# A change to a kernel

A Trainium2 kernel in raw Bass. Each change is traced through the code before it is run; then its result is given, and at the end why.

## The inputs

From the reference program:

~~~python
D_MODEL = 1024
BATCH = 1
SEQ = 128
DEPTH = 2
DEC_BATCH = 1
DEC_SEQ = 512
PAST_LEN = 128
GRID_W = 64
HGRN_HEADS = 8
HGRN_DK = 128
HGRN_DV = 128
HGRN_WIDTH = HGRN_HEADS * HGRN_DK
HGRN_CHUNK = 64
ATTN_HEADS = 16
KV_HEADS = 4
HEAD_DIM = 64
ATTN_WIDTH = ATTN_HEADS * HEAD_DIM
KV_WIDTH = KV_HEADS * HEAD_DIM
Q_BLOCK = 128
ATTN_SCALE = HEAD_DIM ** -0.5
ROPE_THETA = 10000.0
PEER_HEADS = 8
PEER_KEY_DIM = 256
PEER_HALF = PEER_KEY_DIM // 2
N_KEYS = 128
N_EXPERTS = N_KEYS * N_KEYS
PEER_TOPK = 16
PEER_BLOCK = 128
DEEPNORM_ALPHA = (2 * DEPTH) ** 0.25
DEEPNORM_BETA = (8 * DEPTH) ** -0.25
EPS = 1e-6
IN_SIZES = (HGRN_WIDTH, HGRN_WIDTH, HGRN_WIDTH, HGRN_WIDTH, HGRN_WIDTH, ATTN_WIDTH, KV_WIDTH, KV_WIDTH, D_MODEL, D_MODEL)
IN_COLS = sum(IN_SIZES)
IN_OFFSETS = tuple(np.cumsum(IN_SIZES)[:-1].tolist())
kernel_name = 'hybrid_hgrn2_gqa_peer_diffusion_step'
_drawn_inputs = setup_inputs
def setup_inputs(seed: int = 0) -> dict:
    key = jax.random.key(seed)
    ks = jax.random.split(key, 26)
    def nrm(k, shape, s):
        return jax.random.normal(k, shape, jnp.float32) * s
    D = D_MODEL
    return {
        'x_prompt': nrm(ks[0], (BATCH, SEQ, D), 1.0),
        'x_sample': nrm(ks[1], (DEC_BATCH, DEC_SEQ, D), 1.0),
        'cache_attn_k': nrm(ks[2], (DEC_BATCH, DEPTH, PAST_LEN, KV_HEADS, HEAD_DIM), 1.0),
        'cache_attn_v': nrm(ks[3], (DEC_BATCH, DEPTH, PAST_LEN, KV_HEADS, HEAD_DIM), 1.0),
        'state_hgrn': nrm(ks[4], (DEC_BATCH, DEPTH, 2, HGRN_HEADS, HGRN_DK, HGRN_DV), 0.5),
        'c': nrm(ks[5], (DEC_BATCH, D), 1.0),
        'c_ctx': nrm(ks[6], (D,), 1.0),
        'w_mod': nrm(ks[7], (DEPTH, D, 6 * D), 0.5 * D ** -0.5),
        'b_mod': nrm(ks[8], (DEPTH, 6 * D), 0.02),
        'w_in': nrm(ks[9], (DEPTH, D, IN_COLS), D ** -0.5),
        'hgrn_lb_logits': nrm(ks[10], (2, DEPTH, HGRN_WIDTH), 0.1),
        'hgrn_norm_g': 1.0 + nrm(ks[11], (DEPTH, HGRN_DV), 0.02),
        'q_norm_g': 1.0 + nrm(ks[12], (DEPTH, HEAD_DIM), 0.02),
        'k_norm_g': 1.0 + nrm(ks[13], (DEPTH, HEAD_DIM), 0.02),
        'w_branch_rec': nrm(ks[14], (DEPTH, HGRN_WIDTH, D), HGRN_WIDTH ** -0.5),
        'w_branch_att': nrm(ks[15], (DEPTH, ATTN_WIDTH, D), ATTN_WIDTH ** -0.5),
        'w_out': nrm(ks[16], (DEPTH, D, D), DEEPNORM_BETA * D ** -0.5),
        'ln1_g': 1.0 + nrm(ks[17], (DEPTH, D), 0.02),
        'ln1_b': nrm(ks[18], (DEPTH, D), 0.02),
        'ln2_g': 1.0 + nrm(ks[19], (DEPTH, D), 0.02),
        'ln2_b': nrm(ks[20], (DEPTH, D), 0.02),
        'peer_w_query': nrm(ks[21], (DEPTH, D, PEER_HEADS * PEER_KEY_DIM), D ** -0.5),
        'peer_sub_keys': nrm(ks[22], (DEPTH, PEER_HEADS, 2, N_KEYS, PEER_HALF), PEER_HALF ** -0.5),
        'peer_u': nrm(ks[23], (DEPTH, N_EXPERTS, D), D ** -0.5),
        'peer_v': nrm(ks[24], (DEPTH, N_EXPERTS, D), DEEPNORM_BETA),
    }
def setup_inputs(seed=0):
    import zlib
    import numpy as np
    out = dict(_drawn_inputs(seed))
    spreads = {}
    factors = {'cache_attn_k': 8.0,
     'cache_attn_v': 8.0,
     'state_hgrn': 8.0,
     'hgrn_norm_g': 8.0,
     'q_norm_g': 8.0,
     'k_norm_g': 7.553}
    for name, (base, spread) in spreads.items():
        noise = np.random.default_rng([zlib.crc32(name.encode()), seed]).standard_normal(out[name].shape)
        drawn = base * np.exp(spread * noise) if base else spread * noise
        out[name] = __import__('jax').numpy.asarray(drawn.astype(out[name].dtype))
    for name, factor in factors.items():
        out[name] = (out[name] * factor).astype(out[name].dtype)
    return out
~~~

## The kernel

This version passes the check below. Parts that the changes do not touch are left out, as marked.

~~~python
from contextlib import ExitStack
import numpy as np
import concourse.bass as bass
from concourse import mybir
F32 = mybir.dt.float32
U32 = mybir.dt.uint32
U8 = mybir.dt.uint8
ALU = mybir.AluOpType
ACT = mybir.ActivationFunctionType
AX = mybir.AxisListType
P = 128
DEPTH = 2
D = 1024
KD = D // P
NT = 5
T = NT * P
LAT = T - P
HALF = T // 2
HEADS = 8
KV = 4
HD = 64
QH = 16
# ... lines 23 to 29 left out
CB = 512
ALPHA = float((2 * DEPTH) ** 0.25)
EPS = 1e-6
SCALE = HD ** -0.5
# ... lines 34 to 36 left out
ROWS = 8
# ... lines 38 to 46 left out
def build(nc, ins, outs):
    with ExitStack() as ctx:
        def sb(name, shape, dt=F32):
            return ctx.enter_context(nc.sbuf_tensor(name, shape, dt))
        def sem(name):
            return ctx.enter_context(nc.semaphore(name))
        x = sb("x", [P, NT, D])
        ring = sb("ring", [P, 2, KD, CB])
        ident = sb("ident", [P, P])
        cos = sb("cos", [P, NT - 1, 32])
        sin = sb("sin", [P, NT - 1, 32])
# ... lines 58 to 60 left out
        bmod = sb("bmod", [P, DEPTH, 48])
        modv = sb("modv", [P, 48, 2])
        cond = sb("cond", [P, KD, 2])
        rows_g = sb("rows_g", [P, DEPTH, P + 2 * HD])
# ... lines 65 to 67 left out
        small = sb("small", [P, 256])
        layer_base = sb("layer_base", [P, 1])
        hT = sb("hT", [P, KD, T])
        late = sb("late", [P, 8192])
        arena = sb("arena", [P, 23552])
        banks = ctx.enter_context(nc.psum_tensor("banks", [P, 8, 512], F32))
        def pair(b, n=T):
            return banks[:, b:b + 2, :].rearrange("p a n -> p (a n)")[:, 0:n]
        def halves(b):
            return banks[:, b:b + 2, 0:HALF]
        class Region:
            def __init__(self, base, at=0):
                self.base, self.at = base, at
            def take(self, n):
                self.at += n
                assert self.at <= self.base.shape[1], (self.at, self.base.shape)
# ... lines 84 to 89 stand in the diff
        hq, hv, hk0, hk1, ksum, sc = (reg.take(T) for _ in range(6))
        hk = [hk0, hk1]
        sig = [reg.take(T) for _ in range(2)]
        gl = [r3(reg.take(NT * 129), 129) for _ in range(2)]
        pre = [r3(reg.take(NT * 129), 129) for _ in range(2)]
        E = [reg.take(T) for _ in range(2)]
        X = [reg.take(T) for _ in range(2)]
        qdec = [reg.take(T) for _ in range(2)]
        reg2 = Region(late)
        kdT = [reg2.take(T) for _ in range(2)]
        S = [r3(reg2.take(4 * P), P) for _ in range(2)]
        hnew = r3(reg2.take(2 * P), P)
        o1 = reg2.take(T)
        osq = reg2.take(T)
        tot = r3(reg2.take(2 * NT), NT)
        oattT = r3(arena[:, 0:5120], T)
        reg = Region(arena, 10240)
        qkv = r3(reg.take(NT * 1536), 1536)
# ... lines 108 to 121 stand in the diff
        sgB = [reg.take(HALF) for _ in range(2)]
        y1 = reg.take(HALF)
        y2 = reg.take(HALF)
# ... lines 125 to 134 left out
        reg = Region(late, 6144)
# ... lines 136 to 150 left out
        w_free = [sem(f"w_free{s}") for s in range(2)]
        bank_free = [sem(f"bank_free{b}") for b in range(8)]
        to_act = [sem(f"to_act{b}") for b in range(8)]
# ... lines 154 to 159 stand in the diff
        v_ready, ksum_ready, tot_ready = sem("v_ready"), sem("ksum_ready"), sem("tot_ready")
        dif_ready = [sem(f"dif_ready{b}") for b in range(2)]
        exp_ready = [sem(f"exp_ready{b}") for b in range(2)]
        e_free = [sem(f"e_free{b}") for b in range(2)]
        x_ready = [sem(f"x_ready{b}") for b in range(2)]
        kdt_ready, sc_ready, state_ready = sem("kdt_ready"), sem("sc_ready"), sem("state_ready")
        hnew_ready, hnew_sent = sem("hnew_ready"), sem("hnew_sent")
# ... lines 167 to 180 stand in the diff
        var_ready, std_ready = sem("var_ready"), sem("std_ready")
# ... lines 182 to 187 left out
        row_free = [sem(f"row_free{j}") for j in range(ROWS)]
        dots_ready, gelu_ready, wv_ready = sem("dots_ready"), sem("gelu_ready"), sem("wv_ready")
        acc_zero, acc_seen, acc_done = sem("acc_zero"), sem("acc_seen"), sem("acc_done")
        acc_free = sem("acc_free")
# ... lines 192 to 208 left out
        def _(sp):
            with sp.Fori(0, DEPTH * NB // 2) as i:
                for s in range(2):
                    sp.wait_ge(w_free[s], 1)
                    sp.sem_inc(w_free[s], -1)
# ... lines 214 to 219 left out
                         ).then_inc(stored, 16)
# ... lines 221 to 228 stand in the diff
            nc.gpsimd.memset(layer_base[:], 0.0)
            pool.wait_ge(init, INIT)
            with pool.Fori(0, DEPTH) as l:
# ... lines 232 to 237 left out
                with pool.Fori(0, HEADS) as h:
                    pool.wait_ge(pre_ready, 2)
                    pool.sem_inc(pre_ready, -2)
                    for n, (d, s) in enumerate(units):
# ... lines 242 to 244 left out
                        pool.wait_ge(e_free[n % 2], 1)
                        pool.sem_inc(e_free[n % 2], -1)
# ... lines 247 to 250 left out
                    for n, (d, to_end) in enumerate([(0, 0), (0, 1), (1, 1), (1, 0)]):
                        base = pre[d][:, :, 1 - d:129 - d]
                        ref = pre[d][:, :, 128 * to_end:128 * to_end + 1].to_broadcast([P, NT, P])
                        pool.wait_ge(e_free[n % 2], 1)
                        pool.sem_inc(e_free[n % 2], -1)
                        nc.gpsimd.tensor_tensor(r3(E[n % 2], P), base, ref, ALU.subtract
                                                ).then_inc(dif_ready[n % 2], 1)
# ... lines 258 to 269 stand in the diff
                pool.wait_ge(sk_arrived, 1)
                pool.sem_inc(sk_arrived, -1)
                nc.gpsimd.tensor_copy(skT, ring[:, B_SK % 2].rearrange("p k (a n) -> p (k a) n", n=NKEYS)[:, 0:16])
                pool.drain().then_inc(sk_ready, 1)
                pool.drain().then_inc(w_free[B_SK % 2], 1)
                phase_barrier(pool, "pool")
                with pool.Fori(0, NT) as t:
                    pool.wait_ge(idx_ready, 1)
                    pool.sem_inc(idx_ready, -1)
                    for table in ("peer_u", "peer_v"):
                        with pool.Fori(0, SLOTS // ROWS) as i:
                            for r in range(0, ROWS, STAGED):
                                for j in range(r, r + STAGED):
                                    pool.wait_ge(row_free[j], 1)
                                    pool.sem_inc(row_free[j], -1)
# ... lines 285 to 298 left out
        def _(act):
# ... lines 300 to 314 left out
            def square_root(n):
                act.wait_ge(var_ready, 1)
                act.sem_inc(var_ready, -1)
                nc.scalar.activation(small[:, 0:n], small[:, 0:n], ACT.Sqrt).then_inc(std_ready, 1)
            with act.Fori(0, DEPTH) as l:
                phase_barrier(act, "act")
                for k in range(KD):
# ... lines 322 to 324 left out
                    nc.scalar.activation(hT[:, k, 0:P], banks[:, b, 0:P], ACT.Identity,
                                         bias=modv[:, SH1 * 8 + k, 0:1], scale=modv[:, SC1 * 8 + k, 0:1]
# ... lines 327 to 337 left out
                with act.Fori(0, HEADS) as h:
# ... lines 339 to 345 left out
                    for d in range(2):
# ... lines 347 to 349 left out
                        nc.scalar.activation(hk[d].rearrange("p (a n) -> p a n", a=2), halves(b), ACT.Sigmoid,
                                             scale=-1.0).then_inc(kneg_ready, 1)
# ... lines 352 to 357 left out
                    for d in range(2):
                        c = bass.ds((l * 2 + d) * HEADS + h, 1)
                        nc.scalar.activation(gl[d][:, :, 1:129], r3(sig[d], P), ACT.Ln,
                                             bias=lbf[:, c], scale=omlb[:, c]).then_inc(log_ready, 1)
# ... lines 362 to 383 left out
                    for d in range(2):
                        act.dma_start(outs[4][bass.ds((l * 2 + d) * HEADS + h, 1)].rearrange("a p n -> p (a n)"),
                                      hnew[:, d, :]).then_inc(hnew_sent, 16)
                    act.wait_ge(to_act[4], 1)
                    act.sem_inc(to_act[4], -1)
                    nc.scalar.activation(osq, pair(4), ACT.Square).then_inc(osq_ready, 1)
# ... lines 390 to 395 left out
                act.dma_start(kpast, ins["cache_k"][bass.ds(l, 1)].rearrange("a p n -> p (a n)")).then_inc(past_full, 16)
                act.dma_start(vpast, ins["cache_v"][bass.ds(l, 1)].rearrange("a p n -> p (a n)")).then_inc(past_full, 16)
                for g in range(3 * NT):
                    b = g % 8
                    c = (1024, 0, 512)[g // NT]
# ... lines 401 to 410 stand in the diff
                for kp in range(2):
                    act.wait_ge(to_act[2 * kp], 1)
# ... lines 413 to 457 stand in the diff
                with act.Fori(0, KD):
                    for f in range(2):
                        act.wait_ge(sg_free[f], 1)
                        act.sem_inc(sg_free[f], -1)
# ... lines 462 to 501 left out
                def peer_act(t, more):
# ... lines 503 to 512 left out
                    for first, count, mine in ((0, TURNS_A, ALL_ROWS), (TURNS_A, TURNS - TURNS_A, PE_ROWS)):
                        with act.Fori(0, count) as i:
                            for n, j in enumerate(mine):
                                act.wait_ge(diag_used, 1)
                                act.sem_inc(diag_used, -1)
                                nc.scalar.activation(diag[n % DIAGS], ident[:], ACT.Copy,
                                                     scale=wv[:, bass.ds((i + first) * ROWS + j, 1)]
# ... lines 520 to 531 left out
        def _(pe):
# ... lines 533 to 547 left out
            def at(b, t):
                return banks[:, b + t // 4, t % 4 * P:(t % 4 + 1) * P]
# ... lines 550 to 558 left out
            with pe.Fori(0, DEPTH) as l:
                with pe.Fori(0, B_GATE // 2):
                    for s in range(2):
                        pe.wait_ge(w_full[s], 16)
# ... lines 563 to 574 stand in the diff
                    pe.wait_ge(bank_free[4 + b], 1)
                    pe.sem_inc(bank_free[4 + b], -1)
                    nc.tensor.transpose(banks[:, 4 + b, 0:P], x[:, 0, k * P:(k + 1) * P], ident[:]
# ... lines 578 to 582 left out
                    last.then_inc(to_dve[b], 1)
# ... lines 584 to 665 left out
                for g in range(3 * NT):
# ... lines 667 to 671 left out
                    if g % NT == NT - 1:
# ... lines 673 to 680 stand in the diff
                    for t in range(NT + 1):
                        src = qkv[:, t, 1024 + kp * P:1024 + (kp + 1) * P] if t < NT else kpast[:, kp * P:(kp + 1) * P]
                        last = nc.tensor.transpose(at(2 * kp, t), src, ident[:])
# ... lines 684 to 746 stand in the diff
                        s = (B_MIX + n) % 2
                        pe.wait_ge(w_full[s], 16)
                        pe.sem_inc(w_full[s], -16)
                        for f in range(2):
                            for c, rhs in enumerate([hT, hT, orecT, oattT]):
# ... lines 752 to 758 left out
                                last.then_inc((to_act if c < 2 else to_dve)[b], 1)
                        pe.drain().then_inc(w_free[s], 1)
# ... lines 761 to 817 left out
                with pe.Fori(0, NT) as t:
# ... lines 819 to 843 left out
                    pe.drain().then_inc(acc_free, 1)
# ... lines 845 to 847 left out
        def _(dve):
# ... lines 849 to 851 left out
            m = r3(small[:, 0:16], 8)
            V.tensor_tensor(m, z[0], z[1], ALU.max)
# ... lines 854 to 859 stand in the diff
            V.tensor_copy(masks[:].rearrange("p n i -> p (n i)"), arena[:, 0:(2 * NL + 1) * P])
# ... lines 861 to 868 left out
            V.tensor_scalar(lbf[:, 16:32], lbf[:, 16:32], LOG_FLOOR, None, ALU.add).then_inc(lb_ready, 1)
            dve.drain()
            def inverse_root(n):
                dve.drain().then_inc(var_ready, 1)
                dve.wait_ge(std_ready, 1)
                dve.sem_inc(std_ready, -1)
                V.reciprocal(small[:, 0:n], small[:, 0:n])
                dve.drain()
# ... lines 877 to 913 left out
            with dve.Fori(0, DEPTH) as l:
                with dve.Fori(0, B_GATE // 2) as i:
# ... lines 916 to 925 stand in the diff
                                    1.0, None, ALU.add)
                phase_barrier(dve, "dve")
                for k in range(KD):
                    b = k % 4
                    dve.wait_ge(to_dve[b], 1)
                    dve.sem_inc(to_dve[b], -1)
                    V.tensor_scalar(hT[:, k, P:T], banks[:, b, :], modv[:, SC1 * 8 + k, 1:2],
                                    modv[:, SH1 * 8 + k, 1:2], ALU.mult, ALU.add).then_inc(bank_free[b], 1)
                phase_barrier(dve, "dve")
                phase_barrier(dve, "dve")
                with dve.Fori(0, HEADS) as h:
# ... lines 937 to 1001 left out
                    V.tensor_tensor(r3(o1, P), r3(pair(4), P), small[:, 0:NT].unsqueeze(2).to_broadcast([P, NT, P]),
                                    ALU.mult).then_inc(bank_free[4], 1)
                    dve.drain()
                    V.tensor_tensor(r3(o1, P), r3(o1, P), rows_g[:, bass.ds(l, 1), 0:P].to_broadcast([P, NT, P]),
                                    ALU.mult)
                    dve.drain()
# ... lines 1008 to 1067 stand in the diff
                        dve.wait_ge(sg_ready[f], 1)
                        dve.sem_inc(sg_ready[f], -1)
                        dve.wait_ge(to_dve[4 * f + 2], 1)
                        dve.sem_inc(to_dve[4 * f + 2], -1)
                        V.tensor_tensor(y1, banks[:, 4 * f + 2, 0:HALF], sgA[f], ALU.mult
                                        ).then_inc(bank_free[4 * f + 2], 1)
                        dve.wait_ge(to_dve[4 * f + 3], 1)
                        dve.sem_inc(to_dve[4 * f + 3], -1)
                        V.tensor_tensor(y2, banks[:, 4 * f + 3, 0:HALF], sgB[f], ALU.mult
                                        ).then_inc(bank_free[4 * f + 3], 1)
                        dve.drain().then_inc(sg_free[f], 1)
# ... lines 1079 to 1145 left out
                def peer_dve(t, more):
                    ht = h2[:, bass.ds(t, 1), :].rearrange("p a n -> p (a n)")
                    with dve.Fori(0, TURNS) as i:
                        for j in range(ROWS):
                            dve.wait_ge(row_full[j], (((l * NT + t) * 2) * TURNS + i + 1) * 16)
                            V.scalar_tensor_tensor(grow[j], grow[j], 1.0, ht, ALU.mult, ALU.mult,
                                                   accum_out=av[:, bass.ds(i * ROWS + j, 1)]
# ... lines 1153 to 1206 left out
def rotary_tables():
# ... lines 1208 to 1210 left out
    return [np.ascontiguousarray(f(ang).astype(np.float32).reshape(NT - 1, P, 32).transpose(1, 0, 2))
            for f in (np.cos, np.sin)]
def layout(inputs):
    a = {k: np.asarray(v) for k, v in inputs.items()}
# ... lines 1215 to 1221 stand in the diff
    def block(w):
        return w.reshape(KD, P, CB).transpose(1, 0, 2).reshape(P, KD * CB)
# ... lines 1224 to 1238 left out
    cos, sin = rotary_tables()
# ... lines 1240 to 1273 left out
~~~

## The check

Each version is built for the chip and then run in the instruction-level simulator with its race detector on. The run must end, and the outputs must be finite and agree with the reference within bounds. A version can fail by a data race, a semaphore race, a deadlock, NaN or inf, wrong values, a read of memory that it has not written, or a refusal by the build. The simulator fills memory that was never written with NaN and refuses most reads of bytes that still belong to an earlier tile. The race detector takes semaphore waits and drains, with what follows from them, as order. Queue order serves between TensorE's matmuls and transposes, except in the row-tile case below; on another engine it does not order a compute instruction's write after an earlier compute instruction's read, whatever the distance. It also counts as data races, when nothing orders them, two engines on one PSUM bank and 32-partition quadrant, reads included; two matmuls from different row tiles of one tiling mode into one bank and quadrant; and two Pool instructions in which different Q7 cores both read or both write the same 16 partitions, the cores being counted from each operand's start partition. A wait on an engine's compute instruction covers its earlier compute instructions. Most reads of SBUF or PSUM bytes last written under another tensor's name are refused, padding included.

## Change 1, to the kernel above

~~~diff
--- before.py
+++ after.py
@@ -84,6 +84,7 @@
                 return self.base[:, self.at - n:self.at]
         def r3(ap, b):
             return ap.rearrange("p (a b) -> p a b", b=b)
+        modrows = arena[0:2, 0:6 * D]
         sgate = r3(arena[:, 0:5120], D)
         orecT = r3(arena[:, 5120:10240], T)
         reg = Region(arena, 10240)
@@ -108,14 +109,16 @@
         KT = r3(reg.take(2 * 768), 768)
         kpast = reg.take(256)
         vpast = reg.take(256)
-        qstage = r3(reg.take(T), P)
-        qTs = reg.take(T)
+        qTs = [reg.take(T) for _ in range(2)]
         pr = [reg.take(T) for _ in range(2)]
-        PTc = [reg.take(P) for _ in range(2)]
         reg2 = Region(late)
-        PT = [r3(reg2.take(NT * LAT), LAT) for _ in range(2)]
-        nt1 = reg2.take(1280)
-        nt2 = reg2.take(1280)
+        PT = [r3(reg2.take(T), P) for _ in range(2)]
+        onorm = reg2.take(T)
+        qstage = [r3(reg2.take(T), P) for _ in range(2)]
+        nt1 = reg2.take(NT * CB)
+        nt2 = arena[:, 0:NT * CB]
+        low = [small[:, 128 + 10 * b:138 + 10 * b] for b in range(2)]
+        psum = [small[:, 148 + 10 * b:158 + 10 * b] for b in range(2)]
         yT = r3(arena[:, 10240:15360], T)
         reg = Region(arena, 15360)
         sgA = [reg.take(HALF) for _ in range(2)]
@@ -154,6 +157,7 @@
         to_dve = [sem(f"to_dve{b}") for b in range(8)]
         left = {e: sem(f"left_{e}") for e in ("pe", "act", "dve")}
         enter = {e: sem(f"enter_{e}") for e in ("pe", "act", "dve")}
+        modrows_ready = sem("modrows_ready")
         heads_set = sem("heads_set")
         s0_full = sem("s0_full")
         kneg_ready, log_ready, pre_ready = sem("kneg_ready"), sem("log_ready"), sem("pre_ready")
@@ -167,14 +171,14 @@
         osq_ready, ms_ready, rms_ready = sem("osq_ready"), sem("ms_ready"), sem("rms_ready")
         o1_ready = sem("o1_ready")
         qkv_ready, past_full = sem("qkv_ready"), sem("past_full")
-        qkn_pool, qkn_pe, qkn_act = sem("qkn_pool"), sem("qkn_pe"), sem("qkn_act")
+        qkn_pool, kn_pe, kn_act = sem("qkn_pool"), sem("kn_pe"), sem("kn_act")
         kvnew_sent, kt_ready = sem("kvnew_sent"), sem("kt_ready")
-        qst_ready, qst_free, qts_ready = sem("qst_ready"), sem("qst_free"), sem("qts_ready")
-        max_ready = [sem(f"max_ready{b}") for b in range(2)]
-        prob_raw = [sem(f"prob_raw{b}") for b in range(2)]
+        qst_ready = [sem(f"qst_ready{b}") for b in range(2)]
+        qst_free = [sem(f"qst_free{b}") for b in range(2)]
+        low_ready = [sem(f"low_ready{b}") for b in range(2)]
         prob_ready = [sem(f"prob_ready{b}") for b in range(2)]
         pt_ready = [sem(f"pt_ready{b}") for b in range(2)]
-        pt_free = [sem(f"pt_free{b}") for b in range(2)]
+        onorm_ready = sem("onorm_ready")
         sg_ready = [sem(f"sg_ready{b}") for b in range(2)]
         sg_free = [sem(f"sg_free{b}") for b in range(2)]
         bc_ready, ln_full = sem("bc_ready"), sem("ln_full")
@@ -221,8 +225,8 @@
             sp.wait_ge(stored, 32)
         @block.gpsimd
         def _(pool):
-            for s in w_free + e_free + pt_free + sg_free + row_free + bank_free \
-                    + [qst_free, acc_free]:
+            for s in w_free + e_free + qst_free + sg_free + row_free + bank_free \
+                    + [acc_free]:
                 pool.sem_inc(s, 1)
             pool.sem_inc(hnew_sent, 32)
             pool.sem_inc(diag_used, DIAGS - 1)
@@ -258,12 +262,12 @@
                 phase_barrier(pool, "pool")
                 pool.wait_ge(qkn_pool, 1)
                 pool.sem_inc(qkn_pool, -1)
-                for kp in range(2):
-                    with pool.Fori(0, 4) as i:
-                        pool.wait_ge(qst_free, 1)
-                        pool.sem_inc(qst_free, -1)
-                        nc.gpsimd.tensor_copy(qstage, qkv[:, :, bass.ds((kp * 4 + i) * P, P)]
-                                              ).then_inc(qst_ready, 1)
+                with pool.Fori(0, QH // 4) as i:
+                    for b in range(2):
+                        pool.wait_ge(qst_free[b], 1)
+                        pool.sem_inc(qst_free[b], -1)
+                        nc.gpsimd.tensor_copy(qstage[b], qkv[:, :, bass.ds((2 * i + b) * P, P)]
+                                              ).then_inc(qst_ready[b], 1)
                 phase_barrier(pool, "pool")
                 phase_barrier(pool, "pool")
                 phase_barrier(pool, "pool")
@@ -401,10 +405,15 @@
                     act.wait_ge(to_act[b], 1)
                     act.sem_inc(to_act[b], -1)
                     nc.scalar.copy(qkv[:, g % NT, c:c + CB], banks[:, b, :]).then_inc(bank_free[b], 1)
-                act.drain().then_inc(qkv_ready, 1)
-                square_root(NT * 20)
-                act.wait_ge(qkn_act, 1)
-                act.sem_inc(qkn_act, -1)
+                    if g % NT == NT - 1:
+                        act.drain().then_inc(qkv_ready, 1)
+                    if g == NT + 1:
+                        square_root(NT * KV)
+                    if g == 2 * NT + 1:
+                        square_root(NT * 8)
+                square_root(NT * 8)
+                act.wait_ge(kn_act, 1)
+                act.sem_inc(kn_act, -1)
                 for n in range(2):
                     act.dma_start(outs[2 + n][bass.ds(l, 1)].rearrange("a p n -> p (a n)"),
                                   qkv[:, 0, 1024 + 256 * n:1280 + 256 * n]).then_inc(kvnew_sent, 16)
@@ -413,45 +422,48 @@
                     act.sem_inc(to_act[2 * kp], -1)
                     nc.scalar.copy(KT[:, kp, :], pair(2 * kp, 768)).then_inc(bank_free[2 * kp], 1)
                     act.drain().then_inc(kt_ready, 1)
-                for kp in range(2):
-                    with act.Fori(0, 4) as i:
-                        act.wait_ge(to_act[6], 1)
-                        act.sem_inc(to_act[6], -1)
-                        nc.scalar.copy(qTs, pair(6)).then_inc(bank_free[6], 1)
-                        act.drain().then_inc(qts_ready, 1)
-                        def probs(u):
-                            n = P if u % NT == 0 else T
-                            act.wait_ge(max_ready[u % 2], 1)
-                            act.sem_inc(max_ready[u % 2], -1)
-                            nc.scalar.activation(pr[u % 2][:, 0:n], pair(2 * (u % 2), n), ACT.Exp,
-                                                 bias=small[:, 128 + u % 2:129 + u % 2], scale=SCALE,
-                                                 accum_out=small[:, 130 + u % 2:131 + u % 2]
-                                                 ).then_inc(prob_raw[u % 2], 1)
-                            act.drain().then_inc(bank_free[2 * (u % 2)], 1)
-                        def evacuate(u):
-                            half, qt = divmod(u, NT)
+                def queries(b):
+                    act.wait_ge(to_act[4], 1)
+                    act.sem_inc(to_act[4], -1)
+                    nc.scalar.copy(qTs[b], pair(4)).then_inc(bank_free[4], 1)
+                    act.sem_inc(qst_free[b], 1)
+                def exponentials(b, u):
+                    n = P if u % NT == 0 else T
+                    act.wait_ge(low_ready[u % 2], 1)
+                    act.sem_inc(low_ready[u % 2], -1)
+                    nc.scalar.activation(pr[u % 2][:, 0:n], pair(2 * (u % 2), n), ACT.Exp,
+                                         bias=low[b][:, u:u + 1], scale=-1.0, accum_out=psum[b][:, u:u + 1]
+                                         ).then_inc(prob_ready[u % 2], 1)
+                def deliver(p):
+                    act.wait_ge(to_act[4], 1)
+                    act.sem_inc(to_act[4], -1)
+                    nc.scalar.copy(oattT[:, bass.ds(p, 1), :].rearrange("p a n -> p (a n)"), pair(4)
+                                   ).then_inc(bank_free[4], 1)
+                def att_pair(b, before, more):
+                    for u in range(2 * NT):
+                        if u % 2 == 0:
                             act.wait_ge(to_act[4], 1)
                             act.sem_inc(to_act[4], -1)
-                            if qt == 0:
-                                act.wait_ge(pt_free[half], 1)
-                                act.sem_inc(pt_free[half], -1)
-                                nc.scalar.copy(PTc[half], banks[:, 4, 0:P]).then_inc(bank_free[4], 1)
-                            else:
-                                nc.scalar.copy(PT[half][:, :, (qt - 1) * P:qt * P], r3(pair(4), P)
-                                               ).then_inc(bank_free[4], 1)
-                            if qt == NT - 1:
-                                act.drain().then_inc(pt_ready[half], 1)
-                        for u in range(2 * NT):
-                            probs(u)
-                            if u:
-                                evacuate(u - 1)
-                        evacuate(2 * NT - 1)
-                        act.wait_ge(to_act[6], 1)
-                        act.sem_inc(to_act[6], -1)
-                        nc.scalar.copy(oattT[:, bass.ds(kp * 4 + i, 1), 0:P].rearrange("p a n -> p (a n)"),
-                                       banks[:, 7, 0:P])
-                        nc.scalar.copy(oattT[:, bass.ds(kp * 4 + i, 1), P:T].rearrange("p a n -> p (a n)"),
-                                       banks[:, 6, :]).then_inc(bank_free[6], 1)
+                            n = 1 if u % NT == 0 else NT
+                            nc.scalar.copy(PT[0][:, 0:n, :], r3(pair(4, n * P), P)).then_inc(bank_free[4], 1)
+                            act.drain().then_inc(pt_ready[0], 1)
+                        if u + 2 < 2 * NT:
+                            exponentials(b, u + 2)
+                        elif more:
+                            exponentials(1 - b, u + 2 - 2 * NT)
+                        if u == 1 and before is not None:
+                            deliver(before)
+                        if u == 5 and more:
+                            queries(1 - b)
+                queries(0)
+                for u in range(2):
+                    exponentials(0, u)
+                att_pair(0, None, True)
+                with act.Fori(0, QH // 4 - 1) as i:
+                    att_pair(1, 2 * i, True)
+                    att_pair(0, 2 * i + 1, True)
+                att_pair(1, QH // 2 - 2, False)
+                deliver(QH // 2 - 1)
                 act.wait_ge(kvnew_sent, 32)
                 act.sem_inc(kvnew_sent, -32)
                 phase_barrier(act, "act")
@@ -563,12 +575,19 @@
                         pe.sem_inc(w_full[s], -16)
                         pe.wait_ge(bank_free[s], 1)
                         pe.sem_inc(bank_free[s], -1)
-                        for c in range(4):
-                            for k in range(KD):
-                                last = nc.tensor.matmul(banks[:, s, 2 * c:2 * c + 2], ring[:, s, k, c * P:(c + 1) * P],
-                                                        cond[:, k, :], start=k == 0, stop=k == KD - 1)
+                        for k in range(KD):
+                            last = nc.tensor.matmul(banks[0:2, s, :], cond[:, k, :], ring[:, s, k, :],
+                                                    start=k == 0, stop=k == KD - 1)
                         last.then_inc(to_dve[s], 1)
                         pe.drain().then_inc(w_free[s], 1)
+                pe.wait_ge(modrows_ready, 1)
+                pe.sem_inc(modrows_ready, -1)
+                pe.wait_ge(bank_free[2], 1)
+                pe.sem_inc(bank_free[2], -1)
+                for m in range(48):
+                    last = nc.tensor.transpose(banks[:, 2, 2 * m:2 * m + 2], modrows[:, m * P:(m + 1) * P],
+                                               ident[0:2, 0:2])
+                last.then_inc(to_dve[2], 1)
                 phase_barrier(pe, "pe")
                 for k in range(KD):
                     b = k % 4
@@ -673,8 +692,8 @@
                         pe.drain().then_inc(w_free[s], 1)
                 pe.wait_ge(past_full, 32)
                 pe.sem_inc(past_full, -32)
-                pe.wait_ge(qkn_pe, 1)
-                pe.sem_inc(qkn_pe, -1)
+                pe.wait_ge(kn_pe, 1)
+                pe.sem_inc(kn_pe, -1)
                 for kp in range(2):
                     pe.wait_ge(bank_free[2 * kp], 1)
                     pe.sem_inc(bank_free[2 * kp], -1)
@@ -684,63 +703,89 @@
                     last.then_inc(to_act[2 * kp], 1)
                 pe.wait_ge(kt_ready, 2)
                 pe.sem_inc(kt_ready, -2)
-                for kp in range(2):
-                    with pe.Fori(0, 4):
-                        pe.wait_ge(qst_ready, 1)
-                        pe.sem_inc(qst_ready, -1)
-                        pe.wait_ge(bank_free[6], 1)
-                        pe.sem_inc(bank_free[6], -1)
-                        for t in range(NT):
-                            last = nc.tensor.transpose(at(6, t), qstage[:, t, :], ident[:])
-                        last.then_inc(to_act[6], 1)
-                        pe.drain().then_inc(qst_free, 1)
-                        pe.wait_ge(qts_ready, 1)
-                        pe.sem_inc(qts_ready, -1)
-                        def score(u):
-                            half, qt = divmod(u, NT)
-                            rows = slice(64 * half, 64 * half + 64)
-                            b = 2 * (u % 2)
-                            pe.wait_ge(bank_free[b], 1)
-                            pe.sem_inc(bank_free[b], -1)
-                            lhs = qTs[rows, qt * P:(qt + 1) * P]
-                            if qt == 0:
-                                last = nc.tensor.matmul(banks[:, b, 0:P], lhs, KT[rows, kp, 0:P], start=True, stop=True)
-                            else:
-                                nc.tensor.matmul(banks[:, b, :], lhs, KT[rows, kp, P:T], start=True, stop=True)
-                                last = nc.tensor.matmul(banks[:, b + 1, 0:P], lhs, KT[rows, kp, T:T + P],
-                                                        start=True, stop=True)
-                            last.then_inc(to_dve[b], 1)
-                        def turn(u):
-                            pe.wait_ge(prob_ready[u % 2], 1)
-                            pe.sem_inc(prob_ready[u % 2], -1)
-                            pe.wait_ge(bank_free[4], 1)
-                            pe.sem_inc(bank_free[4], -1)
-                            for j in range(1 if u % NT == 0 else NT):
-                                last = nc.tensor.transpose(at(4, j), pr[u % 2][:, j * P:(j + 1) * P], ident[:])
-                            last.then_inc(to_act[4], 1)
-                        def weigh(half):
-                            rows = slice(64 * half, 64 * half + 64)
-                            c = 1280 + (2 * kp + half) * HD
-                            pe.wait_ge(pt_ready[half], 1)
-                            pe.sem_inc(pt_ready[half], -1)
-                            if half == 0:
-                                pe.wait_ge(bank_free[6], 1)
-                                pe.sem_inc(bank_free[6], -1)
-                            nc.tensor.matmul(banks[rows, 7, 0:P], qkv[:, 0, c:c + HD], PTc[half], start=True, stop=True)
-                            for j in range(NT):
-                                lhs = qkv[:, j + 1, c:c + HD] if j < NT - 1 else vpast[:, c - 1280:c - 1280 + HD]
-                                last = nc.tensor.matmul(banks[rows, 6, :], lhs, PT[half][:, j, :],
-                                                        start=j == 0, stop=j == NT - 1)
-                            last.then_inc(pt_free[half], 1)
-                        score(0)
-                        for u in range(2 * NT):
-                            if u + 1 < 2 * NT:
-                                score(u + 1)
-                            turn(u)
-                            if u == NT + 1:
-                                weigh(0)
-                        weigh(1)
-                        pe.drain().then_inc(to_act[6], 1)
+                def queries(b):
+                    pe.wait_ge(qst_ready[b], 1)
+                    pe.sem_inc(qst_ready[b], -1)
+                    pe.wait_ge(bank_free[4], 1)
+                    pe.sem_inc(bank_free[4], -1)
+                    for t in range(NT):
+                        last = nc.tensor.transpose(at(4, t), qstage[b][:, t, :], ident[:])
+                    last.then_inc(to_act[4], 1)
+                def score(b, u):
+                    half, qt = divmod(u, NT)
+                    rows = slice(64 * half, 64 * half + 64)
+                    c = 2 * (u % 2)
+                    lhs = qTs[b][rows, qt * P:(qt + 1) * P]
+                    if qt == 0:
+                        last = nc.tensor.matmul(banks[:, c, 0:P], lhs, KT[rows, b, 0:P], start=True, stop=True)
+                    else:
+                        nc.tensor.matmul(banks[:, c, :], lhs, KT[rows, b, P:T], start=True, stop=True)
+                        last = nc.tensor.matmul(banks[:, c + 1, 0:P], lhs, KT[rows, b, T:T + P], start=True, stop=True)
+                    last.then_inc(to_dve[c], 1)
+                def turn(u):
+                    pe.wait_ge(prob_ready[u % 2], 1)
+                    pe.sem_inc(prob_ready[u % 2], -1)
+                    pe.wait_ge(bank_free[4], 1)
+                    pe.sem_inc(bank_free[4], -1)
+                    for j in range(1 if u % NT == 0 else NT):
+                        last = nc.tensor.transpose(at(4, j), pr[u % 2][:, j * P:(j + 1) * P], ident[:])
+                    last.then_inc((to_act, to_dve)[u % 2][4], 1)
+                def weigh(b, u):
+                    half, qt = divmod(u, NT)
+                    pe.wait_ge(pt_ready[u % 2], 1)
+                    pe.sem_inc(pt_ready[u % 2], -1)
+                    out = at(6, qt)[:, half * HD:(half + 1) * HD]
+                    c = 1280 + (2 * b + half) * HD
+                    if qt == 0:
+                        last = nc.tensor.matmul(out, PT[u % 2][:, 0, :], qkv[:, 0, c:c + HD], start=True, stop=True)
+                    for j in range(NT if qt else 0):
+                        v = qkv[:, j + 1, c:c + HD] if j < NT - 1 else vpast[:, c - 1280:c - 1280 + HD]
+                        last = nc.tensor.matmul(out, PT[u % 2][:, j, :], v, start=j == 0, stop=j == NT - 1)
+                    if u == 2 * NT - 1:
+                        last.then_inc(to_dve[6], 1)
+                def output():
+                    pe.wait_ge(bank_free[4], 1)
+                    pe.sem_inc(bank_free[4], -1)
+                    for t in range(NT):
+                        last = nc.tensor.transpose(at(4, t), onorm[:, t * P:(t + 1) * P], ident[:])
+                    last.then_inc(to_act[4], 1)
+                def att_pair(b, before, more):
+                    for u in range(2 * NT):
+                        turn(u)
+                        if u + 2 < 2 * NT:
+                            score(b, u + 2)
+                        elif more:
+                            score(1 - b, u + 2 - 2 * NT)
+                        if u == 1 and before:
+                            pe.wait_ge(onorm_ready, 1)
+                            pe.sem_inc(onorm_ready, -1)
+                            output()
+                        if u == 5 and more:
+                            queries(1 - b)
+                        if u:
+                            weigh(b, u - 1)
+                        elif before:
+                            weigh(1 - b, 2 * NT - 1)
+                for b in (0, 2, 6):
+                    pe.wait_ge(bank_free[b], 1)
+                    pe.sem_inc(bank_free[b], -1)
+                queries(0)
+                pe.wait_ge(bank_free[4], 1)
+                pe.sem_inc(bank_free[4], -1)
+                pe.sem_inc(bank_free[4], 1)
+                for u in range(2):
+                    score(0, u)
+                att_pair(0, False, True)
+                with pe.Fori(0, QH // 4 - 1):
+                    att_pair(1, True, True)
+                    att_pair(0, True, True)
+                att_pair(1, True, False)
+                weigh(1, 2 * NT - 1)
+                pe.wait_ge(onorm_ready, 1)
+                pe.sem_inc(onorm_ready, -1)
+                output()
+                for b in (0, 2, 6):
+                    pe.sem_inc(bank_free[b], 1)
                 phase_barrier(pe, "pe")
                 with pe.Fori(0, KD // 2):
                     for n in range(2):
@@ -854,6 +899,7 @@
             dve.drain()
             for j in range(DEPTH):
                 V.tensor_tensor(z[j], z[j], m, ALU.subtract).then_inc(lb_shifted, j)                    if j else V.tensor_tensor(z[j], z[j], m, ALU.subtract)
+            V.tensor_scalar(rows_g[:, :, P:P + HD], rows_g[:, :, P:P + HD], -SCALE, None, ALU.mult)
             dve.wait_ge(lb_exped, 1)
             V.tensor_tensor(m, z[0], z[1], ALU.add)
             V.memset(lbf[:, 0:16], LOG_FLOOR)
@@ -916,10 +962,14 @@
                     for s in range(2):
                         dve.wait_ge(to_dve[s], 1)
                         dve.sem_inc(to_dve[s], -1)
-                        V.tensor_tensor(
-                            modv[:, bass.ds((2 * i + s) * 4, 4), :], r3(banks[:, s, 0:8], 2),
-                            bmod[:].rearrange("p l m -> p (l m)")[:, bass.ds(l * 48 + (2 * i + s) * 4, 4)]
-                            .unsqueeze(2).to_broadcast([P, 4, 2]), ALU.add).then_inc(bank_free[s], 1)
+                        V.tensor_copy(modrows[:, bass.ds((2 * i + s) * CB, CB)], banks[0:2, s, :]
+                                      ).then_inc(bank_free[s], 1)
+                dve.drain().then_inc(modrows_ready, 1)
+                dve.wait_ge(to_dve[2], 1)
+                dve.sem_inc(to_dve[2], -1)
+                V.tensor_tensor(modv[:], r3(banks[:, 2, 0:96], 2),
+                                bmod[:, bass.ds(l, 1), :].rearrange("p a m -> p (a m)").unsqueeze(2)
+                                .to_broadcast([P, 48, 2]), ALU.add).then_inc(bank_free[2], 1)
                 dve.drain()
                 for part in (SC1, SC2):
                     V.tensor_scalar(modv[:, part * 8:part * 8 + 8, :], modv[:, part * 8:part * 8 + 8, :],
@@ -1008,60 +1058,75 @@
                     V.tensor_tensor(r3(o1, P), r3(o1, P), sgate[:, :, bass.ds(h * P, P)], ALU.mult
                                     ).then_inc(o1_ready, 1)
                 phase_barrier(dve, "dve")
-                dve.wait_ge(qkv_ready, 1)
-                dve.sem_inc(qkv_ready, -1)
-                for t in range(NT):
-                    V.tensor_tensor(nt1, qkv[:, t, 0:1280], qkv[:, t, 0:1280], ALU.mult)
-                    dve.drain()
-                    V.tensor_reduce(small[:, 20 * t:20 * t + 20], r3(nt1, HD), AX.X, ALU.add)
-                    dve.drain()
-                V.tensor_scalar(small[:, 0:100], small[:, 0:100], 1.0 / HD, EPS, ALU.mult, ALU.add)
-                inverse_root(100)
-                for t in range(NT):
-                    v = r3(qkv[:, t, 0:1280], HD)
-                    V.tensor_tensor(v, v, small[:, 20 * t:20 * t + 20].unsqueeze(2).to_broadcast([P, 20, HD]), ALU.mult)
-                    dve.drain()
-                    V.tensor_tensor(v[:, 0:QH], v[:, 0:QH],
-                                    rows_g[:, bass.ds(l, 1), P:P + HD].to_broadcast([P, QH, HD]), ALU.mult)
-                    V.tensor_tensor(v[:, QH:20], v[:, QH:20],
-                                    rows_g[:, bass.ds(l, 1), P + HD:P + 2 * HD].to_broadcast([P, KV, HD]), ALU.mult)
-                    dve.drain()
-                    if t:
-                        c, s = (y[:, t - 1:t, :].to_broadcast([P, 20, 32]) for y in (cos, sin))
-                        a, b = r3(nt1, HD), r3(nt2, HD)
-                        V.tensor_tensor(a[:, :, 0:32], v[:, :, 0:32], c, ALU.mult)
-                        V.tensor_tensor(a[:, :, 32:64], v[:, :, 0:32], s, ALU.mult)
-                        V.tensor_tensor(b[:, :, 0:32], v[:, :, 32:64], s, ALU.mult)
-                        V.tensor_tensor(b[:, :, 32:64], v[:, :, 32:64], c, ALU.mult)
-                        dve.drain()
-                        V.tensor_tensor(v[:, :, 0:32], a[:, :, 0:32], b[:, :, 0:32], ALU.subtract)
-                        V.tensor_tensor(v[:, :, 32:64], a[:, :, 32:64], b[:, :, 32:64], ALU.add)
-                for s in (qkn_pool, qkn_pe, qkn_act):
-                    dve.drain().then_inc(s, 1)
-                for kp in range(2):
-                    with dve.Fori(0, 4):
-                        def highest(u):
-                            b = 2 * (u % 2)
-                            dve.wait_ge(to_dve[b], 1)
-                            dve.sem_inc(to_dve[b], -1)
-                            c = small[:, 128 + u % 2:129 + u % 2]
-                            V.reduce_max(c, pair(b, P if u % NT == 0 else T), AX.X)
-                            dve.drain()
-                            V.tensor_scalar(c, c, -SCALE, None, ALU.mult).then_inc(max_ready[u % 2], 1)
-                        def normalise(u):
-                            n = P if u % NT == 0 else T
-                            dve.wait_ge(prob_raw[u % 2], 1)
-                            dve.sem_inc(prob_raw[u % 2], -1)
-                            c = small[:, 130 + u % 2:131 + u % 2]
-                            V.reciprocal(c, c)
-                            dve.drain()
-                            V.tensor_scalar(pr[u % 2][:, 0:n], pr[u % 2][:, 0:n], c, None, ALU.mult
-                                            ).then_inc(prob_ready[u % 2], 1)
-                        for u in range(2 * NT):
-                            highest(u)
-                            if u:
-                                normalise(u - 1)
-                        normalise(2 * NT - 1)
+                for c, heads, gain in ((1024, KV, P + HD), (0, 8, P), (512, 8, P)):
+                    n = heads * HD
+                    dve.wait_ge(qkv_ready, 1)
+                    dve.sem_inc(qkv_ready, -1)
+                    v = qkv[:, :, c:c + n].rearrange("p t (h d) -> p t h d", d=HD)
+                    a, b = (y[:, 0:NT * n].rearrange("p (t h d) -> p t h d", t=NT, d=HD) for y in (nt1, nt2))
+                    V.tensor_tensor(a, v, v, ALU.mult)
+                    dve.drain()
+                    V.tensor_reduce(small[:, 0:NT * heads], r3(nt1[:, 0:NT * n], HD), AX.X, ALU.add)
+                    dve.drain()
+                    V.tensor_scalar(small[:, 0:NT * heads], small[:, 0:NT * heads], 1.0 / HD, EPS, ALU.mult, ALU.add)
+                    inverse_root(NT * heads)
+                    V.tensor_tensor(v, v, r3(small[:, 0:NT * heads], heads).unsqueeze(3)
+                                    .to_broadcast([P, NT, heads, HD]), ALU.mult)
+                    dve.drain()
+                    V.tensor_tensor(v, v, rows_g[:, bass.ds(l, 1), gain:gain + HD].unsqueeze(2)
+                                    .to_broadcast([P, NT, heads, HD]), ALU.mult)
+                    dve.drain()
+                    lat = v[:, 1:NT]
+                    cs, sn = (y[:].unsqueeze(2).to_broadcast([P, NT - 1, heads, 32]) for y in (cos, sin))
+                    V.tensor_tensor(a[:, 1:NT, :, 0:32], lat[:, :, :, 0:32], cs, ALU.mult)
+                    V.tensor_tensor(a[:, 1:NT, :, 32:64], lat[:, :, :, 0:32], sn, ALU.mult)
+                    V.tensor_tensor(b[:, 1:NT, :, 0:32], lat[:, :, :, 32:64], sn, ALU.mult)
+                    V.tensor_tensor(b[:, 1:NT, :, 32:64], lat[:, :, :, 32:64], cs, ALU.mult)
+                    dve.drain()
+                    V.tensor_tensor(lat[:, :, :, 0:32], a[:, 1:NT, :, 0:32], b[:, 1:NT, :, 0:32], ALU.subtract)
+                    V.tensor_tensor(lat[:, :, :, 32:64], a[:, 1:NT, :, 32:64], b[:, 1:NT, :, 32:64], ALU.add)
+                    dve.drain()
+                    if c == 1024:
+                        dve.drain().then_inc(kn_pe, 1)
+                        dve.drain().then_inc(kn_act, 1)
+                dve.drain().then_inc(qkn_pool, 1)
+                def lowest(b, u):
+                    c = 2 * (u % 2)
+                    dve.wait_ge(to_dve[c], 1)
+                    dve.sem_inc(to_dve[c], -1)
+                    V.tensor_reduce(low[b][:, u:u + 1], pair(c, P if u % NT == 0 else T), AX.X, ALU.min
+                                    ).then_inc(low_ready[u % 2], 1)
+                def normalise(b):
+                    dve.wait_ge(to_dve[6], 1)
+                    dve.sem_inc(to_dve[6], -1)
+                    V.reciprocal(psum[b], psum[b])
+                    dve.drain()
+                    V.tensor_tensor(onorm.rearrange("p (t h d) -> p t h d", t=NT, d=HD),
+                                    pair(6).rearrange("p (t h d) -> p t h d", t=NT, d=HD),
+                                    psum[b].rearrange("p (h t) -> p t h", h=2).unsqueeze(3)
+                                    .to_broadcast([P, NT, 2, HD]), ALU.mult).then_inc(onorm_ready, 1)
+                def att_pair(b, before, more):
+                    for u in range(2 * NT):
+                        if u % 2:
+                            dve.wait_ge(to_dve[4], 1)
+                            dve.sem_inc(to_dve[4], -1)
+                            n = 1 if u % NT == 0 else NT
+                            V.tensor_copy(PT[1][:, 0:n, :], r3(pair(4, n * P), P)).then_inc(bank_free[4], 1)
+                            dve.drain().then_inc(pt_ready[1], 1)
+                        if u + 2 < 2 * NT:
+                            lowest(b, u + 2)
+                        elif more:
+                            lowest(1 - b, u + 2 - 2 * NT)
+                        if u == 0 and before:
+                            normalise(1 - b)
+                for u in range(2):
+                    lowest(0, u)
+                att_pair(0, False, True)
+                with dve.Fori(0, QH // 4 - 1):
+                    att_pair(1, True, True)
+                    att_pair(0, True, True)
+                att_pair(1, True, False)
+                normalise(1)
                 phase_barrier(dve, "dve")
                 with dve.Fori(0, KD) as n:
                     for f in range(2):
@@ -1215,7 +1280,7 @@
     w_in = a["w_in"]
     off = np.cumsum([0, 1024, 1024, 1024, 1024, 1024, 1024, 256, 256, 1024, 1024])
     hq, hff, hfb, hi, hg, aq, ak, av, ga, gb = (w_in[:, :, off[n]:off[n + 1]] for n in range(10))
-    order = [h for kp in range(2) for i in range(4) for h in (8 * kp + i, 8 * kp + 4 + i)]
+    order = [h for i in range(4) for kp in range(2) for h in (8 * kp + i, 8 * kp + 4 + i)]
     aq = aq.reshape(DEPTH, D, QH, HD)[:, :, order].reshape(DEPTH, D, D)
     watt = a["w_branch_att"].reshape(DEPTH, QH, HD, D)[:, order].reshape(DEPTH, D, D)
     sk = a["peer_sub_keys"].transpose(0, 4, 1, 2, 3).reshape(DEPTH, P, 2048)
~~~

### Trace

1. Hunks in order.
 - `modrows = arena[0:2, 0:6*D]`: columns 0..6143, two partitions.
 - Buffers: `qTs` doubled, `PTc` gone. In `late`: `PT`, `onorm`, `qstage`, `nt1`. `nt2` moves to `arena` 0..2559; `low`/`psum` to `small` 128..167.
 - Semaphores: `modrows_ready`, `kn_pe`, `kn_act`, `low_ready`, `onorm_ready`, and paired `qst_*`. `max_ready`, `prob_raw`, `qts_ready`, `pt_free` go.
 - Pool: `qst_free` list; four trips of two staged pairs.
 - ACT: `qkv_ready` three times, three square roots, new attention pipeline.
 - PE: modulation with `cond` stationary into banks 0/1, 48 transposes into bank 2; attention on banks 0..7.
 - DVE: query gain times -SCALE; `modrows` copies; normalisation by three column groups; attention.
 - Layout: head order i outer, kp inner.

2. Space. `arena`: 10240 + 7680 + 1536 + 512 + 1280 + 1280 = 22528 of 23552. `late`: 1280 + 640 + 1280 + 2560 = 5760, under the 6144 where another region starts. The `small` slices end at 168 of 256.

3. Modulation. The matmul contracts 128 partitions, giving [2, 512] in `banks[0:2, s, :]`, one bank. DVE copies it to columns (2i+s)*512. With 48 chunks (6144 columns), i runs 0..5 and the last copy ends at 6144. Chunk m = (2i+s)*4+c, which is the old `modv` index. The transpose takes [2,128] with `ident[0:2, 0:2]` and writes columns 2m, 2m+1, at most 95. `dve.drain().then_inc(modrows_ready, 1)` orders the rows before PE reads them. All 48 transposes use row tile 0. The bank 2 handshake is `bank_free[2]`, `to_dve[2]`, then back with the add.

4. Do `modrows` overwrite live `arena` bytes in layer 1? DVE waits `to_dve[s]` from this layer's PE matmul, which covers PE's earlier row reads. DVE's own earlier accesses in the layer tail and the setup are partly unseen. In setup the mask copy is followed by a visible drain. After PE's transposes, `phase_barrier(pe, "pe")` precedes the next users.

5. Normalisation. ACT fills column 1024 first for g=0..4, incrementing `qkv_ready` at g=4. DVE takes c=1024, 4 heads, 20 sums; ACT calls `square_root(NT * KV)` at g=6, also 20. Then c=0 is ready at g=9, root of 40 at g=11; c=512 is ready at g=14, root of 40 after the loop. Can two `qkv_ready` increments pile up? The g=9 increment comes after the g=6 root, which waits on DVE's `var_ready`, itself after DVE's decrement; likewise 14 after 11. No ambiguity. Meanwhile ACT writes 0..511 while DVE works on 1024..1279: disjoint.

6. Operand shapes: the largest are [P, 4, heads, 32], three free dims plus partitions. The Trainium skill's VectorE scalar-operand page describes the tensor-tensor layout as three 3-D patterns, and the SBUF page counts the partitions separately from the step pairs. So they fit. The products in `nt1`/`nt2` are drained before the add and subtract, and again before the next group's square. `nt2` shares columns with `oattT`, first written by `deliver`, which follows many DVE semaphores after the last `nt2` read.

7. Key handoffs. `kn_pe` and `kn_act` fire on drains after the K group; PE and ACT take one each. V was copied before the ACT drain at g=4, so the output DMA and PE (through `kt_ready`) see it. `qkn_pool` follows the final drain of both query groups.

8. Sign algebra. Query gain carries -SCALE for both layers, once, before a drain. Scores are s' = -SCALE*q.k; `ALU.min` gives low = -max(SCALE*q.k). Exp(-1.0*s' + low) peaks at 1, so `psum` is at least about 1 and its reciprocal is finite. K gain at `P + HD` is unscaled, so the cache output is unaffected.

9. Pair order. Staged pair 2i+b holds heads 8b+i and 8b+4+i, whose KV heads are 2b and 2b+1: rows halves of `KT[:, b]` and V column 1280+(2b+half)*64. `watt` uses the same order. ACT delivers p=0,2,4 inside the b=1 calls, 1,3,5 in the b=0 calls, then 6 and 7. All eight.

10. Bank 4 sequence on PE: turn0, turn1, output, turn2..turn5, queries, turn6..turn9. ACT takes turn0, deliver at u=1, turn2, turn4, queries at u=5, turn6, turn8; DVE takes the odd ones. Orders agree. Every use first consumes `bank_free[4]`, so only one is outstanding. At the start PE waits for ACT's return after `queries(0)`, then returns the count itself: 1→0→1→0→1.

11. Can scores overwrite unread banks 0..3 without `bank_free`? `score(b, u+2)` follows `turn(u)`, which waits `prob_ready` after ACT's read, itself after `low_ready` from DVE's read. That also separates the row tiles: score 4 (rows 0..63) and score 6 (rows 64..127) both use bank 0, with the round trip of exp 4 between.

12. Buffer reuse. `pr[0]` at exp 2 follows turn 0 through `to_act[4]`; `pr[1]` at exp 3 follows turn 1 through score 3 and DVE. `PT[0]` rewritten for u=2: weigh 0 is issued at step 1, before turn 2, so the wait covers it. `PT[1]` at the next pair's u=1: weigh 9 ran at its u=0. `qTs[1-b]` is copied at u=5; turn 6 waits its `bank_free[4]`, before score at u=8. `qstage[b]` is returned after ACT waited on the transposes; each b is staged four times and queried four times.

13. Banks 6/7. Each weigh group starts and finishes in its own 64 columns before the next group's start flag. The Trainium skill's PSUM page says that flag clears bits, not data, so finished columns survive. u=9 signals `to_dve[6]`; DVE normalises at next u=0, and PE waits `onorm_ready` at u=1 before weigh 0. `psum` order (h t) to t h matches `half, qt = divmod(u, NT)`; ACT's sums reach DVE through turn 9 and `to_dve[4]`.

14. Deadlock? At u=1 PE waits `onorm_ready`: DVE needs only score 2 and weigh 9, both issued. `output` needs DVE's turn 1 copy, available next. The last pair has `more` False on all three engines, and the tail runs weigh, normalise, output, deliver. PE gives back banks 0, 2, 6.

15. `qstage[0]` occupies `late` 1920..2559, over `hnew` at 2304..2559, whose last DMA posts `hnew_sent`. Is that DMA finished? Old `PT` also covered 2304..2559 with ACT writes; the wait is not in the printed lines, 390 to 395 being left out. If it sits before ACT's barrier, Pool's own `phase_barrier` inherits it. This stays open.

16. Weighing: the arithmetic, counts and handshakes agree. The riskiest new access is PE rewriting banks 6/7 after DVE reads them, closed by `pe.wait_ge(onorm_ready, 1)` ahead of `weigh(b, 0)`. Remaining doubt is the unseen `hnew_sent` wait, which would be a data race. The forecast is a pass.

Verdict before the run: it passes the check (chance of passing: 77 in 100).

### Result

The version failed with a data race.

~~~text
PsumBankConflict: PSUM bank conflict (core 0): PE WRITE(banks) and the earlier Activation READ(banks) both use PSUM bank 1, partitions 0-31, and nothing orders them: the earlier instruction is Activation instruction #455 and engine PE is only synchronized with Activation instructions through #454.
Prior Instruction I-788 : ACT TensorCopy out=[dt.float32@arena_set+16384:[[23552, 128], [1, 512]]] in=[dt.float32@banks_set+512:[[4096, 128], [1, 512]]]  update:S[bank_free1]++1
Current Instruction I-2562 :  PE Matmult out=[dt.float32@banks_set+512:[[4096, 128], [1, 128]]] in=[dt.float32@ident_set:[[128, 128], [1, 128]], dt.float32@arena_set+17408:[[23552, 128], [1, 128]]] start_tensor_calc=True stop_tensor_calc=True is_transpose=True tile_size=(128, 128) tile_position=(0, 0) 
~~~

## Trying a fix

ACT's read is the copy of g = 9: `arena_set+16384` is 10240 + 4*1536, token tile 4 at column 0, and `banks_set+512` is bank 1. PE's write is the K transpose with kp = 0, t = 4 (source 10240 + 4*1536 + 1024 = 17408), which `at(0, 4)` puts in bank 1. PE waits only for `bank_free[0]`, last returned by g = 8; `kn_pe` follows the first `qkv_ready`, at g = 4. Before the change, `qkv_ready` followed all fifteen copies, so it also covered the odd banks; the early increment under `if g % NT == NT - 1:` set the fault off. With kp = 1, bank 3 (g = 11) lies open behind bank 2 (g = 10). PE must wait for the odd bank's own count; delaying `kn_pe` would undo the early K handoff.

~~~diff
--- before.py
+++ after.py
@@ -698,4 +698,5 @@
                     pe.wait_ge(bank_free[2 * kp], 1)
                     pe.sem_inc(bank_free[2 * kp], -1)
+                    pe.wait_ge(bank_free[2 * kp + 1], 1)
                     for t in range(NT + 1):
                         src = qkv[:, t, 1024 + kp * P:1024 + (kp + 1) * P] if t < NT else kpast[:, kp * P:(kp + 1) * P]
~~~

The copies of g = 9 and g = 11 return `bank_free[1]` and `bank_free[3]` themselves, so the new waits cover exactly the open reads. They take nothing from the counts, which stay at 1 for the next user, provided PE's partly unseen projection loop consumes one per group, as is likely. ACT reaches both copies without the K transposes, so no cycle arises. Banks 4 to 7 are covered by `kt_ready`. The unseen `hnew_sent` wait and layer 1's `modrows` remain the risks. Chance of passing: 80 in 100.

The patched version failed with a data race.

~~~text
RaceCondition: Single-core race (core 0)
WRITE(late) without proper synchronization with prior op READ(late) that updates hnew_sent to 16, but this WRITE only waited on hnew_sent >= 0 since its last clear or decrement (256 increments before that are not counted). The prior op is SDMA packets on HWDGE queue of Activation (qActDynamicHW) engines 0,1,2,3,4,5,6,7,8,9,10,11,12,13,14,15 (#44 on engine 0).
Prior Instruction I-725 : ACT DMACopy out=[dt.float32@out_4_set:R[Activation_tmp_602][[128, 128], [1, 128]], R64[Activation_bcreg1_lo:Activation_bcreg1_hi]] in=[dt.float32@late_set+2304:[[8192, 128], [1, 128]], R64[Activation_bcreg1_lo:Activation_bcreg1_hi]] queue=qActDynamicHW mode=Copy oob_is_err=True cce_op=AluOpType.bypass single_packet=False ant_dge_precooked=True  update:S[hnew_sent]+=16
[cut]
~~~

### A second try, on top of the first

The run shows the first fault gone; another that it hid now shows, which step 15 left open. The message is cut before the writer's name. `late_set+2304` is `hnew` (1280 + 1024), read by ACT's DMA to `outs[4]`. Of the change's `late` tiles only `qstage[0]` (1920..2559) covers it, so the writer is very likely Pool's `tensor_copy`. Pool's barrier and `qkn_pool` follow the DMA's issue, not its completion; "waited on hnew_sent >= 0" says so. Moving `qstage` from `arena` into `late` set it off. Old `PT` was likely covered by `past_full`, whose later packets on ACT's rings follow those reads. Pool must await the last head's two DMAs, 32 increments. That suits better than moving tiles. The other new `late` tiles miss `hnew`.

~~~diff
--- before.py
+++ after.py
@@ -263,4 +263,5 @@
                 pool.wait_ge(qkn_pool, 1)
                 pool.sem_inc(qkn_pool, -1)
+                pool.wait_ge(hnew_sent, 32)
                 with pool.Fori(0, QH // 4) as i:
                     for b in range(2):
~~~

The message has the first DMA of the last pair reach 16 after 256 counted increments, 32 + 7*32, so the second reaches 32 and the wait ends only when both have landed. Nothing is taken, so the next layer's likely decrement of 32 still balances, and barriers place it after Pool's wait. The earlier decrements precede Pool's barrier. What remains is a fault in layer 1, chiefly `modrows` over `arena` bytes whose last users are not printed. Chance of passing: 77 in 100.

The patched version passed the check.

The pass confirms that the two patches together clear both races. The last was not run without the first, and the patched version was not run on a chip. Each wait cures its fault and gives up an overlap: the K transposes with the Q copies of groups 9 and 11, `qstage` with the `hnew` DMAs. The second message is cut before it names the writer; that a wait on Pool clears the race bears out Pool's `tensor_copy`. "256 counted increments" misreads "not counted", and "Pool must await" overstates: moving tiles would also do. The per-group `bank_free` count and the decrement of 32 were guesses at left-out lines.

## Why change 1 failed

Two rules decide the case. Two engines on one PSUM bank and quadrant must be ordered; this stands in the check.

On a chip an overlap raises `PSUM_COLLISION`, and an early transpose would overwrite Q projections not yet copied. Whether real timing ever meets it is not run.

The second rule is the Trainium skill's DMA page's: only the full completion count shows that a DMA has finished. A barrier after the issue of a DMA on ACT's queue, as here, does not. For the `hnew` reads here, the full count of a later DMA on the same rings serves too, since within one ring a later packet's write comes after an earlier packet's read. So PE's wait on `past_full` covers the `hnew` reads and reaches ACT's later writes, but the path from DVE through `qkn_pool` to Pool does not pass through it.

The trace in hindsight. Step 7 went wrong. It closed the K handoff with "PE and ACT take one each" and never listed the banks that the K transposes write. Step 5 already had the three `qkv_ready` points; setting group 9 against the K event would have shown the gap. Step 11 asked about banks 0..3 but only for scores, and step 16 wrongly found that the handshakes agree and took a later access to banks 6/7 as the riskiest.

Step 15 named the second fault and left it open. The printed `pool.sem_inc(hnew_sent, 32)` hinted at the answer: a credit given at the start lets the first head's wait through, so the last head's DMAs can still be in flight when the heads end. The patched version waits for them on Pool.

Step 6 also misstated a shape: the largest operands are `[P, NT, heads, HD]`, not `[P, 4, heads, 32]`. The count of three free dimensions still holds.

To carry over. When one late ready signal is split into earlier ones, list all that its waiters then write and every PSUM bank that they touch, second banks of a pair included, and find for each what orders it after the earlier accesses. When a buffer moves, do the same for its new bytes, DMA reads included.
